# A change to a kernel

A Trainium2 kernel in Tile. Each change is traced through the code before it is run; then its result is given, and at the end why.

## The inputs

From the reference program:

~~~python
D_MODEL = 1024
BATCH = 1
SEQ = 1024
DEPTH = 2
GRID_W = 64
CTX_LEN = 256
N_EVEN = (DEPTH + 1) // 2
N_ODD = DEPTH // 2
EPS = 1e-6
CONV_W = 4
LRU_WIDTH = D_MODEL // 2
LRU_BLOCKS = 8
LRU_BLOCK = LRU_WIDTH // LRU_BLOCKS
LRU_C = 8.0
RET_HEADS = 4
RET_DK = D_MODEL // 16
RET_DV = D_MODEL // 8
RET_CHUNK = 128
ROPE_BASE = 10000.0
HG_HEADS = 4
HG_DK = D_MODEL // 8
HG_DV = D_MODEL // 8
GDN_HEADS = 4
GDN_DK = D_MODEL // 8
GDN_DV = D_MODEL // 8
LIN_CHUNK = 64
D_FF = 4 * D_MODEL
EV_SIZES = (LRU_WIDTH, LRU_WIDTH, RET_HEADS * RET_DK, RET_HEADS * RET_DK, RET_HEADS * RET_DV, RET_HEADS * RET_DV)
OD_SIZES = (HG_HEADS * HG_DK, HG_HEADS * HG_DK, HG_HEADS * HG_DK, HG_HEADS * HG_DV, HG_HEADS * HG_DV,
            GDN_HEADS * GDN_DK, GDN_HEADS * GDN_DK, GDN_HEADS * GDN_DV, GDN_HEADS * GDN_DV, 2 * GDN_HEADS, 2 * GDN_HEADS)
EV_IN = sum(EV_SIZES)
OD_IN = sum(OD_SIZES)
MIX_WIDTH = LRU_WIDTH + RET_HEADS * RET_DV
F32 = jnp.float32
~~~

## The kernel

This version passes the check below. Parts that the changes do not touch are left out, as marked.

~~~python
from contextlib import ExitStack
from itertools import chain
import numpy as np
import concourse.bass as bass
import concourse.tile as tile
from concourse import mybir
from concourse._compat import with_exitstack
F32 = mybir.dt.float32
F32R = mybir.dt.float32r
U8 = mybir.dt.uint8
BF16 = mybir.dt.bfloat16
AF = mybir.ActivationFunctionType
ALU = mybir.AluOpType
MUL, ADD, SUB, MAX = ALU.mult, ALU.add, ALU.subtract, ALU.max
D = 1024
NC_ = 256
NL = 1024
T = NC_ + NL
KT = D // 128
EPS = 1e-6
PADW = T + 6
LATP = NC_ + 3
ALL_CH = ((NC_, 512), (NC_ + 512, 512), (0, NC_))
OUT_CH = ((0, NC_), (NC_, 512), (NC_ + 512, 512))
LAT_CH = ((NC_, 512), (NC_ + 512, 512))
NQ = 16
PRE = 8
class Ctx:
    pass
# ... lines 30 to 36 stand in the diff
    K.wr = ctx.enter_context(tpool(K, "wr", 2))
    K.wp = ctx.enter_context(tpool(K, "wp", 2))
    K.pmm = ctx.enter_context(tc.tile_pool(name="pmm", bufs=4, space=PS))
    K.psm = ctx.enter_context(tc.tile_pool(name="psm", bufs=4, space=PS))
    K.dram = ctx.enter_context(tc.tile_pool(name="dram", bufs=1, space=bass.MemoryType.DRAM))
    cm = K.const.tile([128, 6, 128], F32, name="cm")
    nc.sync.dma_start(out=cm, in_=A["cm"])
    K.ident, K.ones, K.GT, K.LE, K.LT, K.GE = (cm[:, i, :] for i in range(6))
    K.mhalf = K.const.tile([128, 8], F32, name="mhalf")
    nc.vector.memset(K.mhalf, -0.5)
    K.adab = K.const.tile([128, 2, 48], F32, name="adab")
    nc.sync.dma_start(out=K.adab, in_=A["adab"])
    K.gn = K.const.tile([128, 5, KT], F32, name="gn")
    nc.sync.dma_start(out=K.gn, in_=A["gn"])
    K.mod = [K.const.tile([128, 48, 2], F32, name=f"mod{l}") for l in range(2)]
    K.modA = [K.const.tile([128, 2, KT, 2], F32, name=f"modA{l}") for l in range(2)]
    K.ydr = [[K.dram.tile([128, T], F32, name=f"ydr{l}{k}") for k in range(8)] for l in range(2)]
    K.xdr = K.dram.tile([128, KT, NL], F32, name="xdr")
    K.sdr = [[K.dram.tile([128, 4, 512], F32, name=f"sdr{w}{q}") for q in range(NQ)] for w in range(2)]
    K.hop = {p: [K.dram.tile([128, 512], F32, name=f"hop{p}{q}") for q in range(NQ)] for p in range(1, 8)}
    K.p1dr = [K.dram.tile([128, 512], F32, name=f"p1dr{q}") for q in range(PRE)]
    return K
def load_c(K, pool, tmp):
    nc = K.nc
    s = pool.tile([128, 2, D], F32, name="sbc")
    t = pool.tile([128, D], BF16, name="sdummy")
    for w in range(2):
        nc.sync.dma_start(out=s[:, w, :], in_=K.A["cvec"][w:w + 1, :].to_broadcast([128, D]))
        for o in (0, 512):
            th = tmp.tile([128, 512], F32, name="nt", tag="nt", bufs=2)
            nc.scalar.activation(out=th, in_=s[:, w, o:o + 512], func=AF.Sigmoid)
            nc.vector.tensor_tensor(s[:, w, o:o + 512], s[:, w, o:o + 512], th, MUL)
    return s, t
def ada_tile(K, l, ft, sd, which):
    nc = K.nc
    s, dummy = sd
    raw = K.wr.tile([128, KT, 128], F32, name="raw", tag="raw")
    nc.sync.dma_start(out=raw, in_=K.A["adaT"][l, ft].rearrange("p (k c) -> p k c", c=128))
    r = raw.rearrange("p k c -> p (k c)")
    for w in which:
        nc.vector.scalar_tensor_tensor(
            out=dummy, in0=r, scalar=1.0, in1=s[:, w, :], op0=MUL, op1=MUL,
            accum_out=K.mod[l][:, ft, w:w + 1])
def ada_steps(K, l, m, sd, which=(0, 1)):
    nc = K.nc
    for ft in range(m * 8, m * 8 + 8):
        ada_tile(K, l, ft, sd, which)
        if ft == m * 8 + 7:
            w0, w1 = which[0], which[-1] + 1
            md = K.mod[l][:, m * 8:m * 8 + 8, w0:w1]
            nc.vector.tensor_tensor(
                md, md, K.adab[:, l, m * 8:m * 8 + 8].unsqueeze(2).to_broadcast([128, 8, w1 - w0]), ADD)
            if m in (1, 4):
                g = K.gn[:, 2 * l + (m == 4), :].unsqueeze(2).to_broadcast([128, 8, w1 - w0])
                nc.vector.scalar_tensor_tensor(
                    out=K.modA[l][:, int(m == 4), :, w0:w1], in0=md, scalar=1.0, in1=g, op0=ADD, op1=MUL)
        yield
def ada_rows(K, pool, sT, f0):
    nc = K.nc
    ps = K.psm.tile([128, 512], F32, name="sm", tag="sm")
    for g in range(0, KT, 2):
        raw = pool.tile([128, 2, 512], F32, name="adr", tag="adr", bufs=5)
        nc.sync.dma_start(out=raw, in_=K.A["adaw0"][:, g:g + 2, f0 * 128:f0 * 128 + 512])
        for k in range(g, g + 2):
            nc.tensor.matmul(ps[:2, :], sT[:, k, :], raw[:, k - g, :], start=(k == 0), stop=(k == KT - 1))
    row = pool.tile([2, 512], F32, name="adro", tag="adro", bufs=2)
    nc.scalar.activation(out=row, in_=ps[:2, :], func=AF.Copy)
    return row
def ada_cols(K, row, f0):
    nc = K.nc
    pt = K.psm.tile([128, 512], F32, name="sm", tag="sm")
    for i in range(4):
        nc.tensor.transpose(pt[:, 2 * i:2 * i + 2], row[:, i * 128:(i + 1) * 128], K.ident[:2, :2])
    md = K.mod[0][:, f0:f0 + 4, :]
    nc.vector.tensor_tensor(md, pt[:, 0:8].rearrange("p (f w) -> p f w", w=2),
                            K.adab[:, 0, f0:f0 + 4].unsqueeze(2).to_broadcast([128, 4, 2]), ADD)
    if f0 >= 8:
# ... lines 114 to 136 stand in the diff
            self.q.append(wprep(self.K, self.srcs[self.i]))
            self.i += 1
    def get(self):
        w = self.q.pop(0)
        self.fill()
# ... lines 142 to 148 stand in the diff
    out = K.pmm.tile([128, 512], F32, name="mm", tag="mm")[:M, :n]
    for k in range(kn):
        h, lo = H[k][:, c0:c0 + n], L[k][:, c0:c0 + n]
        nc.tensor.matmul(out, w[:, 0, k, :], h, start=(k == 0), stop=False)
        nc.tensor.matmul(out, w[:, 0, k, :], lo, start=False, stop=False)
        nc.tensor.matmul(out, w[:, 1, k, :], h, start=False, stop=(k == kn - 1))
    return out
def rstd_steps(K, pool, xt, c0, n, ready=lambda: KT, evac=True, order=tuple(range(KT)), nb=2):
    nc = K.nc
    while not ready():
        yield
    acc = pool.tile([128, 512], F32, name="nacc", tag="nacc", bufs=nb)
    nc.scalar.activation(out=acc[:, :n], in_=xt[order[0]][:, c0:c0 + n], func=AF.Square)
    for i in range(1, KT):
        d = order[i]
        while ready() <= i:
            yield
        sq = pool.tile([128, 512], F32, name="nsq", tag="nsq", bufs=2)
        nc.scalar.activation(out=sq[:, :n], in_=xt[d][:, c0:c0 + n], func=AF.Square)
        nc.vector.tensor_tensor(acc[:, :n], acc[:, :n], sq[:, :n], ADD)
        yield
    m = n // 128
    ms = K.psm.tile([128, 512], F32, name="sm", tag="sm")
    for c in range(m):
        nc.tensor.matmul(ms[:, c:c + 1], acc[:, c * 128:(c + 1) * 128], K.ones[:, 0:1], start=True, stop=True)
    v = pool.tile([128, 4], F32, name="nv", tag="nv", bufs=2)
    nc.vector.tensor_scalar(out=v[:, :m], in0=ms[:, :m], scalar1=1.0 / D, scalar2=EPS, op0=MUL, op1=ADD)
    nc.gpsimd.tensor_tensor(v[:, :m], v[:, :m], K.mhalf[:, :m], ALU.pow)
    yield
    pb = K.psm.tile([128, 512], F32, name="sm", tag="sm")
    for c in range(m):
        nc.tensor.transpose(pb[:, c * 128:(c + 1) * 128], v[:, c:c + 1].to_broadcast([128, 128]), K.ident)
    if not evac:
        return pb
    rs = pool.tile([128, 512], F32, name="nrs", tag="nrs", bufs=nb)
    nc.scalar.activation(out=rs[:, :n], in_=pb[:, :n], func=AF.Copy)
    return rs
def rstd_cols(K, pool, xt, c0, n):
    g = rstd_steps(K, pool, xt, c0, n)
    while True:
        try:
            next(g)
        except StopIteration as e:
            return e.value
def norm_apply(K, pool, xt, c0, n, sA, sB, H, L, o0, rs, d):
    nc = K.nc
    if True:
# ... lines 196 to 199 left out
        nc.vector.scalar_tensor_tensor(
            out=L[d][:, o0:o0 + n], in0=t[:, :n], scalar=sB(d), in1=H[d][:, o0:o0 + n].bitcast(F32),
            op0=ADD, op1=SUB)
# ... lines 203 to 207 left out
        K.HL = ([K.big.tile([128, T], F32R, name="hH", tag="hH") for _ in range(KT)],
                [K.big.tile([128, T], F32R, name="hL", tag="hL") for _ in range(KT)])
    return K.HL
def seg_copy_pad(K, dst, ps, c0, n):
    o = 2 + c0 if c0 < NC_ else LATP + 2 + c0 - NC_
    K.nc.scalar.activation(out=dst[:, o:o + n], in_=ps, func=AF.Copy)
# ... lines 214 to 218 left out
def conv(K, xp, out, w, b, lo=0, hi=PADW - 3):
    nc = K.nc
    n = hi - lo
    if b is None:
        nc.vector.tensor_scalar(out=out[:, lo:hi], in0=xp[:, lo:hi], scalar1=w(0), scalar2=None, op0=MUL)
    else:
        nc.vector.tensor_scalar(out=out[:, lo:hi], in0=xp[:, lo:hi], scalar1=w(0), scalar2=b, op0=MUL, op1=ADD)
    for i in range(1, 4):
        nc.vector.scalar_tensor_tensor(
            out=out[:, lo:hi], in0=xp[:, lo + i:hi + i], scalar=w(i), in1=out[:, lo:hi], op0=MUL, op1=ADD)
def lru_params(K, pool):
    nc, A = K.nc, K.A
# ... lines 231 to 248 left out
def softplus(K, pool, out, y, shape, tag):
    nc = K.nc
    e = pool.tile(shape, F32, name="spe", tag=tag + "spe")
    s = pool.tile(shape, F32, name="sps", tag=tag + "sps")
    q = pool.tile(shape, F32, name="spq", tag=tag + "spq")
# ... lines 254 to 265 left out
def lru_tile(K, pool, P, j, xp, G):
    nc = K.nc
    NP = PADW - 3
# ... lines 269 to 274 left out
    for d in range(2):
        ri = [pool.tile([128, NP], F32, name=f"lri{g}", tag=f"lri{g}", bufs=1) for g in range(2)]
        for g in range(2):
            for c0, n in segs:
                ps = K.psm.tile([128, 512], F32, name="sm", tag="sm")
                nc.tensor.matmul(ps[:, :n], wab[:, d, g, :], u[:, c0:c0 + n], start=True, stop=True)
                nc.scalar.activation(out=ri[g][:, c0:c0 + n], in_=ps[:, :n], func=AF.Sigmoid,
                                     bias=P.gb[:, d, g, j:j + 1])
        a, v = ri
# ... lines 284 to 302 left out
        hs.append(h)
    hf, hb = hs
    for o, p0, n in ((0, 0, NC_), (NC_, LATP, NL)):
        nc.vector.tensor_tensor(hf[:, p0:p0 + n], hf[:, p0:p0 + n], hb[:, p0:p0 + n], ADD)
        nc.vector.tensor_tensor(G[:, o:o + n], hf[:, p0:p0 + n], G[:, o:o + n], MUL)
    nc.sync.dma_start(out=K.ydr[0][j], in_=G[:, :T])
def tok_major(K, src, o_of_chunk, dst, nch, evac):
    nc = K.nc
    for g in range(0, nch, 4):
        m = min(4, nch - g)
        ps = K.psm.tile([128, 512], F32, name="sm", tag="sm")
        for c in range(m):
            o = o_of_chunk(g + c)
            nc.tensor.transpose(ps[:, c * 128:(c + 1) * 128], src[:, o:o + 128], K.ident)
        evac(g, m, ps)
def ret_params(K, pool):
    nc, A = K.nc, K.A
# ... lines 320 to 360 left out
def ret_pair(K, pool, P, p, q, k, v):
# ... lines 362 to 364 left out
    for hh in range(2):
# ... lines 366 to 368 left out
        for g, m in CH_GROUPS:
# ... lines 370 to 372 left out
            src = ps[:, :m * 128].rearrange("p (c f) -> p c f", f=128)[:, :, r0:r0 + 64]
            for d in range(2):
                nc.vector.tensor_scalar(out=kd[:, g:g + m, d, :], in0=src, scalar1=P.kd[:, h, d:d + 1],
                                        scalar2=None, op0=MUL)
        vt = pool.tile([128, 10, 128], F32, name="rvt", tag="rvt", bufs=1)
        for g, m in CH_GROUPS:
# ... lines 379 to 381 left out
            nc.scalar.activation(out=vt[:, g:g + m, :], in_=ps[:, :m * 128], func=AF.Copy)
# ... lines 383 to 389 left out
        ordf = list(range(10))
        ordb = [1, 0, 9, 8, 7, 6, 5, 4, 3, 2]
        for g, m in CH_GROUPS:
# ... lines 393 to 398 left out
            nc.scalar.activation(out=snap[0:64, g + 1:g + 1 + nf, :], in_=ps3[0:64, :nf, :], func=AF.Copy)
            if g == 0:
                nc.scalar.activation(out=snap[64:128, 9, :], in_=ps3[64:128, 0, :], func=AF.Copy)
                nc.scalar.activation(out=snap[64:128, 0, :], in_=ps3[64:128, 1, :], func=AF.Copy)
            else:
                lo = 1 if g == 2 else 0
                nc.scalar.activation(out=snap[64:128, g + lo - 1:g + m - 1, :], in_=ps3[64:128, lo:m, :], func=AF.Copy)
# ... lines 406 to 409 left out
        for g, m in CH_GROUPS:
# ... lines 411 to 423 left out
            st = pool.tile([128, 4, 6], F32, name="rst", tag="rst", bufs=2)
            mv = pool.tile([128, 4, 2], F32, name="rmv", tag="rmv", bufs=2)
            for c in range(m):
                nc.vector.bn_stats(out=st[:, c, :], in_=po[:, c * 128:(c + 1) * 128])
                nc.vector.bn_aggr(out=mv[:, c, :], in_=st[:, c, :])
# ... lines 429 to 432 left out
            for c in range(m):
                nc.vector.tensor_scalar(out=on[:, c, :], in0=po[:, c * 128:(c + 1) * 128], scalar1=mv[:, c, 0:1],
                                        scalar2=rs[:, c:c + 1], op0=SUB, op1=MUL)
# ... lines 436 to 440 left out
    nc = K.nc
    nc.scalar.activation(out=dst[:, o:o + n], in_=ps, func=AF.Sigmoid)
    nc.vector.tensor_tensor(dst[:, o:o + n], dst[:, o:o + n], ps, MUL)
def copy_evac(K, dst, ps, o, n):
    K.nc.scalar.activation(out=dst[:, o:o + n], in_=ps, func=AF.Copy)
def acc_x(K, l, m, d, xt, ps, c0, n):
    wi = 1 if c0 < NC_ else 0
    with K.tc.high_priority(offset=100):
        K.nc.vector.scalar_tensor_tensor(out=xt[d][:, c0:c0 + n], in0=ps, scalar=K.mod[l][:, 8 * m + d, wi:wi + 1],
                                     in1=xt[d][:, c0:c0 + n], op0=MUL, op1=ADD)
    K.nacc += 1
    tick(K)
def gemm2(K, l, m, ws, rhs, xt, c0, n):
    nc = K.nc
    for d in range(KT):
        ps = K.pmm.tile([128, 512], F32, name="mm", tag="mm")
        o = ps[:, :n]
        last = len(ws) - 1
        for f, w in enumerate(ws):
            gH, gL = (t[:, c0:c0 + n] for t in rhs[f])
            nc.tensor.matmul(o, w[:, 0, d, :], gH, start=(f == 0), stop=False)
            nc.tensor.matmul(o, w[:, 0, d, :], gL, start=False, stop=False)
            nc.tensor.matmul(o, w[:, 1, d, :], gH, start=False, stop=(f == last))
        acc_x(K, l, m, d, xt, o, c0, n)
def to_hl(K, y, k, c0, n, o=None):
    nc = K.nc
    H, L = hl_tiles(K)
    o = c0 if o is None else o
    nc.scalar.activation(out=H[k][:, c0:c0 + n], in_=y[:, o:o + n], func=AF.Copy)
    nc.vector.tensor_tensor(L[k][:, c0:c0 + n], y[:, o:o + n], H[k][:, c0:c0 + n].bitcast(F32), SUB)
def out_proj(K, npool, l, xt, groups):
    H, L = hl_tiles(K)
    ws = WStream(K, [K.A["wout"][l, d] for d in range(KT)] * len(groups), K.wx)
    for i, chs in enumerate(groups):
        ws.side = int(i == 0)
        for d in range(KT):
            w = ws.get()
            for c0, n in chs:
                acc_x(K, l, 2, d, xt, gemm(K, w, H, L, c0, n), c0, n)
        drain(K)
        queue(K, len(chs) * 5 // 2, *(norm_steps(K, npool, l, 1, xt, c0, n) for c0, n in chs))
def mlp_up(K, pool, w, H, L, gH, gL, c0, n):
    nc = K.nc
    ps = gemm(K, w, H, L, c0, n)
    r = pool.tile([128, 512], F32, name="gr", tag="gr", bufs=2)
# ... lines 486 to 492 stand in the diff
    H, L = hl_tiles(K)
    NB = 16
    A = K.A
    def srcs(b):
        return [A["w1"][l, 2 * b], A["w1"][l, 2 * b + 1], A["w2"][l, 2 * b], A["w2"][l, 2 * b + 1]]
    seq = [(0, chunks[:n0]), (0, chunks[n0:])] + [(b, chunks) for b in range(1, NB - 2)]
    seq += [(b, chs) for chs in tail for b in (NB - 2, NB - 1)]
    ws = WStream(K, [w for b, _ in seq for w in srcs(b)], K.wx)
    hid = [(pool.tile([128, T], F32R, name=f"gH{f}"), pool.tile([128, T], F32R, name=f"gL{f}")) for f in range(2)]
    for i, (b, chs) in enumerate(seq):
        if i == 1:
            drain(K)
        ws.side = int(i > 1)
        for f in range(2):
            w = ws.get()
            for c0, n in chs:
                mlp_up(K, pool, w, H, L, hid[f][0], hid[f][1], c0, n)
                tick(K)
        w2 = [ws.get(), ws.get()]
        for c0, n in chs:
            if b == NB - 1 and c0 + n == T:
                K.nacc = 0
                queue(K, 3, urgent(K, after(c0, n, lambda: K.nacc)))
            gemm2(K, l, 5, w2, hid, xt, c0, n)
            if b == NB - 1 and c0 + n < T:
                queue(K, 2, after(c0, n, lambda: KT))
    drain(K)
class Shifted:
    def __init__(self, t, o):
        self.t, self.o = t, o
    def __getitem__(self, ix):
        p, c = ix
        return self.t[p, c.start - self.o:c.stop - self.o]
def tpool(K, name, bufs=1, side=None):
    return K.tc.tile_pool(name=name, bufs=bufs, side=side, reuse_waits="tile")
class scope:
    def __init__(self, K, name, npx, nw):
        self.K, self.name, self.npx, self.nw = K, name, npx, nw
    def __enter__(self):
        K = self.K
        self.st = ExitStack()
        K.px = self.st.enter_context(tpool(K, "px" + self.name, self.npx))
        K.wx = self.st.enter_context(tpool(K, "wx" + self.name, 1)) if self.nw > 2 else None
    def __exit__(self, *a):
        self.st.close()
def norm_steps(K, pool, l, half, xt, c0, n, ready=lambda: KT):
    H, L = hl_tiles(K)
# ... lines 540 to 545 left out
def urgent(K, g):
    while True:
        with K.tc.high_priority(offset=300):
            if next(g, g) is g:
                return
        yield
def queue(K, rate, *gens):
    K.rate, K.bg = rate, chain(K.bg, *gens)
def tick(K):
    for _ in range(K.rate):
        next(K.bg, None)
def drain(K):
    for _ in K.bg:
# ... lines 559 to 562 left out
def layer0_in(K, e0, dbg):
    nc, A = K.nc, K.A
    H, L = hl_tiles(K)
    apool = e0.enter_context(tpool(K, "ada"))
    K.sr = e0.enter_context(tpool(K, "sr", 2))
    with tpool(K, "n0") as np_:
# ... lines 569 to 574 left out
        def load(c0, n):
            for d in range(KT):
                nc.sync.dma_start(out=xt[d][:, c0:c0 + n], in_=A["xT"][:, d, c0:c0 + n])
# ... lines 578 to 588 left out
        load(*ALL_CH[0])
# ... lines 590 to 592 left out
        load(*ALL_CH[1])
# ... lines 594 to 599 left out
        ws = WStream(K, [A["evw"][f] for f in order], K.wx)
        ada_cols(K, q4, 4)
        load(*ALL_CH[2])
# ... lines 603 to 607 left out
        todo = [(0, m, (0, 1)) for m in (2, 3, 4, 5)]
        todo += [(1, m, (0, 1) if m < 2 else (0,)) for m in (1, 0, 2, 3, 4, 5)]
        K.side = chain.from_iterable(ada_steps(K, l, m, sd, wh) for l, m, wh in todo)
    if dbg == "h0":
        return H, L
    with tpool(K, "t1") as p1:
        P = lru_params(K, p1)
        for j in range(4):
            ws.side = 3 * (j > 0)
# ... lines 617 to 619 left out
            wx, wg = ws.get(), ws.get()
            for c0, n in ALL_CH:
                seg_copy_pad(K, xp, gemm(K, wx, H, L, c0, n), c0, n)
                nc.scalar.activation(out=G[:, c0:c0 + n], in_=gemm(K, wg, H, L, c0, n), func=AF.Gelu_apprx_tanh)
            lru_tile(K, p1, P, j, xp, G)
    with tpool(K, "t2") as p2:
        P = ret_params(K, p2)
        os_ = []
        for p in range(2):
            ws.side = 1
            ts = []
            for i in range(4):
                t = K.px.tile([128, PADW], F32, name="px", tag="px")
                w = ws.get()
                for c0, n in ALL_CH:
                    copy_evac(K, t, gemm(K, w, H, L, c0, n), c0, n)
                ts.append(t)
# ... lines 637 to 639 left out
        ws.side = 0
        for h in range(4):
            z = K.px.tile([128, PADW], F32, name="px", tag="px")
            w = ws.get()
# ... lines 644 to 646 left out
            ys.append(z)
# ... lines 648 to 653 left out
    K.side2 = wsum_steps(K, 1)
# ... lines 655 to 657 left out
        for c0, n in OUT_CH:
# ... lines 659 to 665 left out
    with tpool(K, "t4") as p4:
# ... lines 667 to 675 left out
        for _ in chain(K.side, K.side2):
# ... lines 677 to 679 left out
    nc, A = K.nc, K.A
# ... lines 681 to 695 left out
def gdn_gates(K, pool, tmp, P, H, L):
    nc, A = K.nc, K.A
    raw = tmp.tile([128, KT, 16], F32, name="graw")
    nc.sync.dma_start(out=raw, in_=A["odg"])
    w = tmp.tile([128, 2, KT, 16], F32R, name="gw")
    nc.scalar.activation(out=w[:, 0], in_=raw, func=AF.Copy)
    nc.vector.tensor_tensor(w[:, 1], raw, w[:, 0].bitcast(F32), SUB)
    gt = tmp.tile([16, T], F32, name="ggt")
    for c0, n in ALL_CH:
        copy_evac(K, gt, gemm(K, w, H, L, c0, n, M=16), c0, n)
# ... lines 706 to 741 left out
def conv_silu(K, pool, xp, cw, lo, hi):
    nc = K.nc
    u = pool.tile([128, PADW - 3], F32, name="cu", tag="cu", bufs=1)
    conv(K, xp, u, cw, None, lo, hi)
    for o in range(lo, hi, 512):
        e = min(hi, o + 512)
        nc.scalar.activation(out=xp[:, o:e], in_=u[:, o:e], func=AF.Sigmoid)
        nc.vector.tensor_tensor(xp[:, o:e], u[:, o:e], xp[:, o:e], MUL)
def gdn_spill(K, h, slot, g, m, src):
    K.nc.sync.dma_start(out=K.rec[h][g:g + m, :, slot, :].rearrange("c p t -> p c t"), in_=src)
def gdn_stage1(K, pool, P, h, q, k):
# ... lines 753 to 757 left out
    NP = PADW - 3
    spill = lambda slot, g, m, src: gdn_spill(K, h, slot, g, m, src)
# ... lines 760 to 762 left out
    for g, m in CH_GROUPS:
# ... lines 764 to 769 left out
        st = pool.tile([128, 4, 128], F32, name="gst", tag="gst", bufs=2)
        nc.scalar.activation(out=st[:, :m, :], in_=v3(ps, m), func=AF.Copy)
        spill(2, g, m, st[:, :m, :])
# ... lines 773 to 787 left out
    for g, m in CH_GROUPS:
        Ds = []
        for d, (lhs, msk) in enumerate(((K.GT, K.LE), (K.LT, K.GE))):
# ... lines 791 to 797 left out
            Ds.append(Dd)
        if g >= 2:
# ... lines 800 to 803 left out
            for d in range(2):
                st = pool.tile([128, 4, 128], F32, name="gst", tag="gst", bufs=2)
                nc.vector.tensor_tensor(st[:, :m], v3(ps, m), Ds[d][:, :m], MUL)
                spill(5 + 2 * d, g, m, st[:, :m])
# ... lines 808 to 825 left out
        for b in range(4):
            r = slice(32 * b, 32 * b + 32)
            nc.scalar.activation(out=Wd[r, g:g + m], in_=Wn[r, :m, r], func=AF.Copy)
# ... lines 829 to 852 left out
def gdn_values(K, pool, P, h, v, lr):
    nc = K.nc
    ri = pool.tile([128, 10], F32, name="gri", tag="gri", bufs=2)
    nc.scalar.activation(out=ri, in_=lr, func=AF.Sqrt)
# ... lines 857 to 859 left out
    for g, m in CH_GROUPS:
        ps = sm()
        st = pool.tile([128, 4, 128], F32, name="gst", tag="gst", bufs=2)
        for c in range(m):
            o = pad_chunk(g + c)
            nc.tensor.transpose(ps[:, c * 128:(c + 1) * 128], v[:, o:o + 128], K.ident)
            nc.scalar.activation(out=st[:, c], in_=ps[:, c * 128:(c + 1) * 128], func=AF.Copy, scale=ri[:, g + c:g + c + 1])
        gdn_spill(K, h, 3, g, m, st[:, :m])
def gdn_levels(K, pool, P, h):
# ... lines 869 to 874 left out
    for g, m in CH_GROUPS:
# ... lines 876 to 891 left out
        nc.scalar.activation(out=PT[:, :m], in_=v3(psT, m), func=AF.Copy)
        nc.vector.copy_predicated(PT[:, :m], B3(P.odd, m), Bt)
        nc.scalar.activation(out=Q[:, :m], in_=v3(psB, m), func=AF.Copy)
        nc.scalar.activation(out=Bt, in_=v3(psB, m), func=AF.Copy)
        nc.vector.copy_predicated(Q[:, :m], B3(P.odd, m), F)
        for lev in range(2):
            if lev == 1:
                Q, E = lv(), lv()
                nc.scalar.activation(out=E[0:64, :m], in_=F[0:64], func=AF.Copy)
                nc.scalar.activation(out=E[64:128, :m], in_=Bt[64:128], func=AF.Copy)
                nc.scalar.activation(out=Q[0:64, :m], in_=Bt[0:64], func=AF.Copy)
                nc.scalar.activation(out=Q[64:128, :m], in_=F[64:128], func=AF.Copy)
# ... lines 904 to 907 left out
                nc.scalar.activation(out=PT[:, :m], in_=v3(psT, m), func=AF.Copy)
# ... lines 909 to 923 left out
def gdn_stage2(K, pool, fpool, P, h, keep=None):
# ... lines 925 to 930 left out
    def load(h, d, i):
        c = ORD[d][i]
        t = pool.tile([128, 6, 128], F32, name="grec", tag=f"grec{d}", bufs=2)
        r = K.rec[h][c]
        if d == 0:
            nc.sync.dma_start(out=t, in_=r[:, 0:6]) if c >= 2 else (
                nc.sync.dma_start(out=t[:, 0:1], in_=r[:, 0:1]), nc.sync.dma_start(out=t[:, 2:5], in_=r[:, 2:5]))
        else:
            if c >= 2:
                nc.sync.dma_start(out=t[:, 0:4], in_=r[:, 0:4])
                nc.sync.dma_start(out=t[:, 4:6], in_=r[:, 6:8])
            else:
                nc.sync.dma_start(out=t[:, 0:1], in_=r[:, 0:1])
                nc.sync.dma_start(out=t[:, 2:4], in_=r[:, 2:4])
                nc.sync.dma_start(out=t[:, 4:5], in_=r[:, 6:7])
        return t
    recs = {(h, d): load(h, d, 0) for h, d in chains}
    for i in range(10):
        for h, d in chains:
            R = recs[h, d]
            if i < 9:
                recs[h, d] = load(h, d, i + 1)
# ... lines 953 to 966 left out
            if i < 9:
                nc.scalar.activation(out=w2, in_=ps[:, 1], func=AF.Copy, scale=P.s2[:, h, c, d:d + 1])
                nc.tensor.matmul(ps[:, 2], R[:, 2], w2, start=True, stop=True)
            if c >= 2:
# ... lines 971 to 975 left out
                if c not in seen[h]:
                    seen[h][c] = 1
                    nc.scalar.activation(out=oc, in_=ps[:, 3], func=AF.Copy, scale=P.eg[:, c, col:col + 1])
# ... lines 979 to 990 left out
            if d == 1 and i in (7, 9):
                sl, idx = (slice(1, 3), (2, 3, 4, 5)) if i == 7 else (slice(0, 4, 3), (0, 1, 6, 7))
                quad = lambda t: t.rearrange("p (a t) -> p a t", a=4)[:, sl]
                ot = yield from finish_heads(K, fpool, oacc[h].rearrange("p (a b) t -> p a b t", b=2)[:, sl],
                                  lambda c: oacc[h][:, idx[c]], 1.0 / 128,
                                  P.eq[:, h].rearrange("p (a b) -> p a b", b=2)[:, sl],
                                  None if keep is not None else quad(K.ydr[1][4 + h][:, NC_:T]), quad(K.zdr[h]),
                                  3 if keep is None else 4)
                if keep is not None:
                    keep.append((ot, sl))
            yield
def finish_heads(K, pool, o4, oc, sc, bias4, dst, zsrc=None, nb=3):
# ... lines 1003 to 1005 left out
    if zsrc is not None:
# ... lines 1007 to 1013 left out
    if bias4 is None:
# ... lines 1015 to 1018 left out
    on = pool.tile([128, 2, 2, 128], F32, name="fon", tag="s2k", bufs=nb)
# ... lines 1020 to 1024 left out
    if zsrc is None:
        ot = fot()
        nc.scalar.activation(out=ot, in_=pt, func=AF.Copy)
    else:
        nc.vector.tensor_tensor(ot, ot, pt, MUL)
    if dst is not None:
        nc.sync.dma_start(out=dst, in_=pair(ot, 256))
    return ot
def gla_params(K, pool):
    nc, A = K.nc, K.A
    P = Ctx()
    lo = pool.tile([128, 8], F32, name="hlo")
    nc.gpsimd.dma_start(out=lo, in_=A["hlb"])
    e = pool.tile([128, 8], F32, name="hle")
    nc.vector.tensor_tensor(e, lo, lo, SUB)
# ... lines 1040 to 1045 left out
    nc.vector.tensor_tensor(P.lb, e, e, SUB)
# ... lines 1047 to 1054 left out
def gla_head(K, pool, P, h, q, sf, sb, v, late):
# ... lines 1056 to 1059 left out
    for g, m in CH_GROUPS:
# ... lines 1061 to 1064 left out
        nc.scalar.activation(out=vt[:, g:g + m, :], in_=v3(ps, m), func=AF.Copy)
# ... lines 1066 to 1070 left out
    for d, src in enumerate((sf, sb)):
        nc.vector.tensor_scalar(out=src[:, :T], in0=src[:, :T], scalar1=P.om[:, 4 * d + h:4 * d + h + 1],
                                scalar2=P.lb[:, 4 * d + h:4 * d + h + 1], op0=MUL, op1=ADD)
    def group(g, m):
# ... lines 1075 to 1078 left out
        F = [src[:, t0:t0 + n] for src in (sf, sb)]
# ... lines 1080 to 1082 left out
        if lat:
            Qd = pool.tile([128, 2, 512], F32, name="hQ", tag="hQ", bufs=2)
            X.append(Qd)
# ... lines 1086 to 1095 left out
            nc.scalar.activation(out=sc, in_=v3(ps, m), func=AF.Copy)
            scs[g] = sc
        s = 1
        for lev in range(7):
            if lat:
# ... lines 1101 to 1105 left out
                nc.scalar.activation(out=km.rearrange("p (n e s) -> p n e s", e=2, s=s), in_=mix(Kd, 0, n), func=AF.Copy)
# ... lines 1107 to 1123 left out
        for c0 in range(0, m, 2):
# ... lines 1125 to 1130 left out
            nc.scalar.activation(out=kt, in_=v3(ps, 4), func=AF.Copy)
            kts.append((c0, kt))
        for c0, kt in kts:
# ... lines 1134 to 1138 left out
            nc.scalar.activation(out=incs[:, :, g + c0:g + c0 + 2, :].rearrange("p d c v -> p c d v"),
                                 in_=ps.rearrange("p (c d v) -> p c d v", c=2, d=2), func=AF.Copy)
# ... lines 1141 to 1151 left out
    for g, m in CH_GROUPS[1:]:
# ... lines 1153 to 1162 left out
        next(f)
        late.append(f)
def drive(*gens):
    gens = list(gens)
    while gens:
        for g in list(gens):
            if next(g, gens) is gens:
# ... lines 1170 to 1172 left out
def z_tile(K, pool, w, k, tag, bufs):
    H, L = hl_tiles(K)
    for c0, n in LAT_CH:
        zt = pool.tile([128, 512], F32, name="zt", tag=tag, bufs=bufs)
        silu_evac(K, zt, gemm(K, w, H, L, c0, n), 0, n)
        K.nc.sync.dma_start(out=K.zdr[k][:, c0 - NC_:c0 - NC_ + n], in_=zt)
def layer1(K, dbg, out):
    nc, tc, A = K.nc, K.tc, K.A
    H, L = hl_tiles(K)
    K.sc0.__exit__()
    K.rec = [K.dram.tile([10, 128, 8, 128], F32, name=f"rec{h}") for h in range(4)]
    K.sysd = [K.dram.tile([2, 128, 10, 32], F32, name=f"sysd{h}") for h in range(4)]
    K.sysr = [K.dram.tile([80, 32, 32], F32, name=f"sysr{h}") for h in range(4)]
    K.wdr = [K.dram.tile([128, 10, 128], F32, name=f"wdr{h}") for h in range(4)]
    K.zdr = [K.dram.tile([128, NL], F32, name=f"zdr{h}") for h in range(4)]
    with scope(K, "b", 6, 2), tpool(K, "gp") as gp:
# ... lines 1189 to 1192 left out
        with tpool(K, "wx1") as K.wx, ExitStack() as e1:
            order = [f + h for h in range(4) for f in (24, 20, 28, 32)]
            ws = WStream(K, [A["odw"][f] for f in order], K.wx)
            def pre(*which):
                ts = []
                for i in which:
# ... lines 1199 to 1204 left out
                    ts.append((t, ws.get(), i))
# ... lines 1206 to 1210 left out
            for h in range(4):
# ... lines 1212 to 1223 left out
                z_tile(K, p1, ws.get(), h, "gst", 2)
        order = [f + h for h in range(4) for f in (12, 4, 8, 0)] + [16, 17, 18, 19]
        ws = WStream(K, [A["odw"][f] for f in order], ahead=1)
        with tpool(K, "g2", side="right") as p2:
# ... lines 1228 to 1233 left out
            for h in range(4):
                v, sf, sb, q = (npx() for _ in range(4))
                w = ws.get()
# ... lines 1237 to 1239 left out
                for t in (sf, sb):
                    w = ws.get()
                    for c0, n in ALL_CH:
                        nc.scalar.activation(out=t[:, c0:c0 + n], in_=gemm(K, w, H, L, c0, n), func=AF.Sigmoid)
                w = ws.get()
# ... lines 1245 to 1253 left out
                for _ in gla:
                    ns2 += RS2
                    while ns2 >= 1:
                        ns2 -= 1
                        next(s2, None)
            flush()
            for _ in s2:
                pass
        xs = ExitStack()
        xpool = xs.enter_context(tpool(K, "xl", side="right"))
        xt = [Shifted(xpool.tile([128, NL], F32, name=f"xl{d}"), NC_) for d in range(KT)]
        p3 = es.enter_context(tpool(K, "g3"))
        keep = []
        for _ in gdn_stage2(K, p2s, p3, P, 3, keep):
            pass
        ys = []
        for k in range(4):
            z = npx()
            w = ws.get()
            for c0, n in LAT_CH:
                silu_evac(K, z, gemm(K, w, H, L, c0, n), c0, n)
            o = npx()
            nc.gpsimd.dma_start(out=o[:, NC_:T], in_=K.ydr[1][k][:, NC_:T])
            nc.vector.tensor_tensor(z[:, NC_:T], z[:, NC_:T], o[:, NC_:T], MUL)
            ys.append((k, z))
        for k in (4, 5, 6):
            o = npx()
            nc.gpsimd.dma_start(out=o[:, NC_:T], in_=K.ydr[1][k][:, NC_:T])
            ys.append((k, o))
        for c0, n in LAT_CH:
            for k, y in ys:
                to_hl(K, y, k, c0, n)
        if dbg == "y1":
            for k, y in ys:
                nc.sync.dma_start(out=K.ydr[1][k][:, NC_:T], in_=y[:, NC_:T])
        wo = lambda c: [A["wout"][1, d] for d in range(KT)]
        ws = WStream(K, wo(0) + [A["wout"][1, :, :, 7, :].rearrange("d p c -> p d c")] + wo(1))
        for c0, n in LAT_CH:
            for d in range(KT):
                nc.gpsimd.dma_start(out=xt[d][:, c0:c0 + n], in_=K.xdr[:, d, c0 - NC_:c0 - NC_ + n])
        c0, n = LAT_CH[0]
        for d in range(KT):
            acc_x(K, 1, 2, d, xt, gemm(K, ws.get(), H, L, c0, n, kn=7), c0, n)
        for ot, sl in keep:
            quad = lambda t: t[:, NC_:T].rearrange("p (a t) -> p a t", a=4)[:, sl]
            o3 = ot.rearrange("p (a t) -> p a t", a=2)
            if dbg == "y1":
                nc.sync.dma_start(out=quad(K.ydr[1][7]), in_=o3)
            nc.scalar.activation(out=quad(H[7]), in_=o3, func=AF.Copy)
            nc.vector.tensor_tensor(quad(L[7]), o3, quad(H[7]).bitcast(F32), SUB)
        es.close()
    if dbg in ("y1", "gla"):
        xs.close()
# ... lines 1307 to 1318 stand in the diff
            c0, n = LAT_CH[1]
# ... lines 1320 to 1335 stand in the diff
    with tpool(K, "xm") as xp_, tpool(K, "wx8", 2) as wx8, tpool(K, "n8") as np_:
        xt = [Shifted(xp_.tile([128, NL], F32, name=f"xm{d}"), NC_) for d in range(KT)]
        down(K, 1, xt, wx8, rx, lambda c0, n, ready, order: final(K, np_, xt, out, c0, n, ready, order))
# ... lines 1339 to 1345 stand in the diff
            src = K.A[("w1", "w2")[i]][l, 2 * q + f].rearrange("p (s k) c -> p s k c", s=2)[:, :, 2 * hf:2 * hf + 2]
            nc.gpsimd.dma_start(out=raw[:, 4 * f:4 * f + 4].rearrange("p (s k) c -> p s k c", s=2), in_=src)
        return raw
    raw = load(*todo[0])
    yield
    for n, (i, q, hf) in enumerate(todo):
        b = [raw[:, 2 * j:2 * j + 2] for j in range(4)]
        a11, a12, a21, a22 = b if i == 0 else (b[0], b[2], b[1], b[3])
        tt = nc.vector.tensor_tensor
        tt(a22, a21, a22, ADD)
        tt(a21, a11, a21, SUB)
        tt(a11, a22, a11, SUB)
        tt(a12, a12, a11, SUB)
        nc.gpsimd.dma_start(out=K.sdr[i][q][:, :, 256 * hf:256 * hf + 256],
                            in_=raw.rearrange("p (j k) c -> p j (k c)", j=4))
        if n + 1 < len(todo):
            raw = load(*todo[n + 1])
        yield
def up_ops(K, pool):
    H, L = hl_tiles(K)
    t0, t1 = ((c0, c0 + n) for c0, n in LAT_CH)
    cut = lambda k, t: (H[k][:, t[0]:t[1]], L[k][:, t[0]:t[1]])
    ops = {1: [cut(k, t0) for k in range(4)], 2: [cut(k + 4, t0) for k in range(4)],
           3: [cut(k + 4, t1) for k in range(4)], 5: [cut(k, t1) for k in range(4)]}
    for p in (4, 6, 7):
        ops[p] = [tuple(pool.tile([128, 512], F32R, name=f"to{p}{k}{i}") for i in range(2)) for k in range(4)]
    return ops
def split(K, x, op, b=None):
    nc = K.nc
    h, lo = op
    if b is None:
        nc.scalar.activation(out=h, in_=x, func=AF.Copy)
        nc.vector.tensor_tensor(lo, x, h.bitcast(F32), SUB)
    else:
        nc.scalar.activation(out=h, in_=x, func=AF.Identity, bias=b)
        nc.vector.scalar_tensor_tensor(out=lo, in0=x, scalar=b, in1=h.bitcast(F32), op0=ADD, op1=SUB)
def st_norm(K, pool, l, xt, ci, ops):
    nc = K.nc
    c0, n = LAT_CH[ci]
    sA, sB = norm_args(K, l, 1, 0)
    for d in range(KT):
        nc.gpsimd.dma_start(out=K.xdr[:, d, c0 - NC_:c0 - NC_ + n], in_=xt[d][:, c0:c0 + n])
    rs = yield from rstd_steps(K, pool, xt, c0, n, nb=1)
    yield
    x = lambda d, i: xt[d][:, LAT_CH[i][0]:LAT_CH[i][0] + n]
# ... lines 1391 to 1400 left out
    nc.vector.tensor_tensor(df, m[:, 4:8], m[:, 0:4], SUB)
    for j in range(4):
        x11, x12, x21, x22 = x(j, 0), x(j, 1), x(j + 4, 0), x(j + 4, 1)
        stt = lambda out, a, s, b: nc.vector.scalar_tensor_tensor(out=out, in0=a, scalar=s, in1=b, op0=ADD, op1=SUB)
        scale(j)
        nc.vector.tensor_tensor(x11, x12, x11, SUB)
# ... lines 1407 to 1421 left out
def up_prod(K, ps, w, half, op, first, last):
    nc = K.nc
    for k in range(4):
        h, lo = op[k]
        i = 4 * half + k
        nc.tensor.matmul(ps, w[:, 0, i, :], h, start=(first and k == 0), stop=False, skip_group_check=True)
        nc.tensor.matmul(ps, w[:, 0, i, :], lo, start=False, stop=False, skip_group_check=True)
        nc.tensor.matmul(ps, w[:, 1, i, :], h, start=False, stop=(last and k == 3), skip_group_check=True)
    tick(K)
def mm_tile(K):
    return K.pmm.tile([128, 512], F32, name="mm", tag="mm")
def sq_relu(K, dst, src):
    nc = K.nc
    nc.scalar.activation(out=dst, in_=src, func=AF.Relu)
    nc.scalar.activation(out=dst, in_=dst, func=AF.Square)
def first_pair(K, pool, w, q, ops, between=lambda p1: None):
# ... lines 1438 to 1440 left out
    p1 = pool.tile([128, 512], F32, name="sp1", tag="sp1", bufs=2)
    nc.scalar.activation(out=p1, in_=b1, func=AF.Copy)
    between(p1)
    up_prod(K, b1, w, 1, ops[2], False, True)
    h11 = pool.tile([128, 512], F32, name="sh11", tag="sh11", bufs=2)
# ... lines 1446 to 1450 left out
    K.nc.gpsimd.dma_start(out=K.p1dr[q], in_=p1)
def up_quad(K, pool, ws, q, ops):
    nc = K.nc
    til = lambda nm, b: pool.tile([128, 512], F32, name=nm, tag=nm, bufs=b)
    tt = nc.vector.tensor_tensor
# ... lines 1456 to 1458 left out
    def p6(p1):
        nonlocal b2, w
        w = ws.get()
        b2 = mm_tile(K)
        up_prod(K, b2, w, 0, ops[6], True, False)
        tt(u2, b2, p1, ADD)
    def p5():
        nonlocal w3, b3
        w3 = ws.get()
        b3 = mm_tile(K)
        up_prod(K, b3, w3, 0, ops[5], True, False)
    w, w3 = None, None
    if q < PRE:
        p1, h11 = til("sp1", 2), til("sh11", 2)
        nc.sync.dma_start(out=p1, in_=K.p1dr[q])
        nc.sync.dma_start(out=h11, in_=K.hop[1][q])
        p6(p1)
        p5()
        up_prod(K, b2, w, 1, ops[7], False, False)
        tt(u3, b2, p1, ADD)
        tt(h22, b3, u3, ADD)
        b4 = mm_tile(K)
        up_prod(K, b4, ws.get(), 0, ops[3], True, True)
        tt(u2, b3, u2, ADD)
        tt(h12, b4, u2, ADD)
        up_prod(K, b2, w3, 1, ops[4], False, True)
        tt(h21, b2, p1, ADD)
    else:
        p1, h11 = first_pair(K, pool, ws.get(), q, ops, p6)
        up_prod(K, b2, w, 1, ops[7], False, False)
        tt(u3, b2, p1, ADD)
        p5()
        tt(h22, b3, u3, ADD)
        up_prod(K, b2, w3, 1, ops[4], False, True)
        tt(h21, b2, p1, ADD)
        up_prod(K, b3, ws.get(), 0, ops[3], False, True)
        tt(h12, b3, u2, ADD)
    for h in (h22, h21, h12):
        sq_relu(K, h, h)
    t1, t2, t3, t4 = (til(f"st{i}", 1) for i in range(1, 5))
    tt(t1, h12, h11, SUB)
    tt(t3, h22, h12, SUB)
    tt(t2, h22, t1, SUB)
    tt(t4, h21, t2, SUB)
    for p, t in ((2, h21), (3, h22), (5, t1), (7, t3), (6, t2), (4, t4)):
        nc.gpsimd.dma_start(out=K.hop[p][q], in_=t)
def down(K, l, xt, wx, rx, after):
    nc, A = K.nc, K.A
    w2 = A["w2"]
    order = (1, 6, 2, 7, 5, 4, 3)
    def wop(p, q):
        s = lambda i: K.sdr[1][q][:, i].rearrange("p (k c) -> p k c", c=128)
        return {1: lambda: w2[l, 2 * q][:, 0:4], 2: lambda: w2[l, 2 * q + 1][:, 0:4],
                4: lambda: w2[l, 2 * q + 1][:, 4:8], 6: lambda: s(0), 7: lambda: s(1), 3: lambda: s(2),
# ... lines 1513 to 1520 stand in the diff
    (a0, n), (a1, _) = LAT_CH
    bank = {}
    def acc(key, d0, c0):
        for d in range(4):
            acc_x(K, l, 5, d0 + d, xt, bank[key][d], c0, n)
    for p in order:
        key = "B" if p in (6, 7, 4) else "A"
        if p in (1, 6, 5):
            bank[key] = [mm_tile(K) if key == "A" else K.psm.tile([128, 512], F32, name="sm", tag="sm")
                         for _ in range(4)]
        if p == 3:
            queue(K, 1, after(a0, n, lambda: KT, tuple(range(KT))))
        for q in range(NQ):
            w = ws.get()
            rh, rl = (w[:, i, 4:8].rearrange("p k c -> p (k c)") for i in range(2))
            for d in range(4):
                o = bank[key][d]
                nc.tensor.matmul(o, w[:, 0, d, :], rh, start=(p in (1, 6, 5) and q == 0), stop=False, skip_group_check=True)
                nc.tensor.matmul(o, w[:, 0, d, :], rl, start=False, stop=False, skip_group_check=True)
                nc.tensor.matmul(o, w[:, 1, d, :], rh, start=False, stop=(p in (2, 4, 3) and q == NQ - 1),
                                 skip_group_check=True)
            tick(K)
        if p == 1:
            for d0, c0 in ((0, a1), (4, a1), (4, a0)):
                acc("A", d0, c0)
        elif p == 6:
            acc("B", 0, a1)
        elif p == 2:
            acc("A", 0, a0)
        elif p == 7:
            acc("B", 4, a1)
        elif p == 5:
            acc("A", 4, a1)
        elif p == 4:
            acc("B", 4, a0)
        else:
            drain(K)
            K.nacc = 4
            queue(K, 3, urgent(K, after(a1, n, lambda: K.nacc, (4, 5, 6, 7, 0, 1, 2, 3))))
            acc("A", 0, a1)
            drain(K)
def final(K, pool, xt, out, c0, n, ready, order=tuple(range(KT))):
    nc = K.nc
    rs = yield from rstd_steps(K, pool, xt, c0, n, ready, False, order)
    for d in order:
# ... lines 1566 to 1570 left out
def hybrid_kernel(ctx, tc, A, out, dbg=None, D_=None):
    K = setup(ctx, tc, A)
    nc = K.nc
    K.sc0 = scope(K, "a", 8, 3)
# ... lines 1575 to 1591 left out
    if dbg == "h0":
        H, L = r
# ... lines 1594 to 1602 left out
    else:
        layer1(K, dbg, out)
        if dbg == "g1":
            for h in range(4):
                for sl in range(8):
                    lo = 2 if sl in (1, 5, 7) else 0
                    nc.sync.dma_start(out=D_["drec"][h, lo:, :, sl], in_=K.rec[h][lo:, :, sl])
# ... lines 1610 to 1615 left out
def kernel(**inputs):
# ... lines 1617 to 1620 left out
    aps = {n: nc.dram_tensor(n, a.shape, F32, kind="ExternalInput").ap() for n, a in arrays.items()}
# ... lines 1622 to 1627 left out
def host_arrays(I):
    f4 = np.float32
    I = {k: np.asarray(v) for k, v in I.items()}
    A = {}
# ... lines 1632 to 1640 left out
    def ftiles(w):
        k, f = w.shape
        return w.reshape(k // 128, 128, f // 128, 128).transpose(2, 1, 0, 3)
    A["wout"] = np.stack([ftiles(I["mix_w_out"][l]) for l in range(2)])
    A["w1"] = np.stack([ftiles(I["mlp_w1"][l]) for l in range(2)])
# ... lines 1646 to 1672 left out
    for lev in range(7):
        w = 1 << lev
        hm.append((l_ // (2 * w) == i_ // (2 * w)) & (l_ // w != i_ // w))
# ... lines 1676 to 1692 left out
~~~

## The check

Each version is built for the chip and then run in the instruction-level simulator with its race detector on. The run must end, and the outputs must be finite and agree with the reference within bounds. A version can fail by a data race, a semaphore race, a deadlock, NaN or inf, wrong values, a read of memory that it has not written, or a refusal by the build. The simulator fills memory that was never written with NaN and refuses most reads of bytes that still belong to an earlier tile. Tile gives a tile its slot at its first write; tiles of one tag take their slots in the order in which the code first writes them, while other ready work may be reordered; a deadlock over slots is found when the kernel is built. The race detector takes semaphore waits and drains, with what follows from them, as order. Queue order serves between TensorE's matmuls and transposes, except in the row-tile case below; on another engine it does not order a compute instruction's write after an earlier compute instruction's read, whatever the distance. It also counts as data races, when nothing orders them, two engines on one PSUM bank and 32-partition quadrant, reads included; two matmuls from different row tiles of one tiling mode into one bank and quadrant; and two Pool instructions in which different Q7 cores both read or both write the same 16 partitions, the cores being counted from each operand's start partition. A wait on an engine's compute instruction covers its earlier compute instructions. Most reads of SBUF or PSUM bytes last written under another tensor's name are refused, padding included.

## Change 1, to the kernel above

~~~diff
--- before.py
+++ after.py
@@ -30,7 +30,7 @@
 def setup(ctx, tc, A):
     K = Ctx()
     nc = K.nc = tc.nc
-    K.tc, K.A, K.side, K.side2, K.bg, K.rate, K.nacc = tc, A, iter(()), iter(()), iter(()), 0, 0
+    K.tc, K.A, K.side, K.side2, K.bg, K.rate, K.nacc, K.last = tc, A, iter(()), iter(()), iter(()), 0, 0, None
     PS = bass.MemoryType.PSUM
     K.const = ctx.enter_context(tc.tile_pool(name="const", bufs=1))
     K.big = ctx.enter_context(tc.tile_pool(name="big", bufs=8))
@@ -114,23 +114,47 @@
         nc.vector.scalar_tensor_tensor(
             out=K.modA[0][:, 0, f0 - 8:f0 - 4, :], in0=md, scalar=1.0,
             in1=K.gn[:, 0, f0 - 8:f0 - 4].unsqueeze(2).to_broadcast([128, 4, 2]), op0=ADD, op1=MUL)
+def rawt(K):
+    t = K.rl[K.ri % len(K.rl)].tile([128, KT, 128], F32, name="raw", tag="raw")
+    K.ri += 1
+    return t
 def wprep(K, src):
     nc = K.nc
-    pool, rp = K.wl[K.wi % len(K.wl)], K.rl[K.wi % len(K.rl)]
+    pool = K.wl[K.wi % len(K.wl)]
     K.wi += 1
-    raw = rp.tile([128, KT, 128], F32, name="raw", tag="raw")
-    parts = src if isinstance(src, list) else [(0, KT, src)]
-    for lo, hi, ap in parts:
-        nc.sync.dma_start(out=raw[:, lo:hi], in_=ap)
-    n = parts[-1][1]
+    if callable(src):
+        raw = src()
+    else:
+        parts = src if isinstance(src, list) else [(0, KT, src)]
+        raw = rawt(K)[:, :parts[-1][1]]
+        for lo, hi, ap in parts:
+            nc.sync.dma_start(out=raw[:, lo:hi], in_=ap)
+    n = raw.shape[1]
     w = pool.tile([128, 2, KT, 128], F32R, name="w", tag="w")
-    nc.scalar.activation(out=w[:, 0, :n], in_=raw[:, :n], func=AF.Copy)
-    nc.vector.tensor_tensor(w[:, 1, :n], raw[:, :n], w[:, 0, :n].bitcast(F32), SUB)
+    nc.scalar.activation(out=w[:, 0, :n], in_=raw, func=AF.Copy)
+    nc.vector.tensor_tensor(w[:, 1, :n], raw, w[:, 0, :n].bitcast(F32), SUB)
     return w
+def quad_srcs(K, l, q, first):
+    st = {}
+    tt = K.nc.vector.tensor_tensor
+    def load(f):
+        st[f] = rawt(K)
+        K.nc.sync.dma_start(out=st[f], in_=K.A["w1"][l, 2 * q + f])
+        return st[f]
+    def sums():
+        a = st[0] if first else load(0)
+        b = load(1)
+        s = rawt(K)
+        tt(s[:, 4:8], a[:, 0:4], b[:, 0:4], SUB)
+        tt(b[:, 0:4], b[:, 0:4], b[:, 4:8], ADD)
+        tt(s[:, 0:4], b[:, 0:4], a[:, 0:4], SUB)
+        tt(a[:, 4:8], a[:, 4:8], s[:, 0:4], SUB)
+        return s
+    return ([lambda: load(0)] if first else []) + [sums, lambda: st[1], lambda: st[0][:, 4:8]]
 class WStream:
-    def __init__(self, K, srcs, *extra, ahead=2):
+    def __init__(self, K, srcs, *extra, ahead=2, raws=()):
         self.K, self.srcs, self.ahead, self.side = K, list(srcs), ahead, 0
-        self.q, self.i, K.wi, K.wl, K.rl = [], 0, 0, [K.wp, K.wp, *extra], [K.wr]
+        self.q, self.i, K.wi, K.ri, K.wl, K.rl = [], 0, 0, 0, [K.wp, K.wp, *extra], [K.wr, K.wr, *raws]
         self.fill()
     def fill(self):
         while self.i < len(self.srcs) and len(self.q) < self.ahead:
@@ -142,7 +166,9 @@
         for _ in range(self.side):
             with self.K.tc.high_priority(offset=-30):
                 next(self.K.side, None)
-                next(self.K.side2, None)
+                if self.K.last is not None:
+                    with self.K.tc.issue_after(self.K.last):
+                        next(self.K.side2, None)
         return w
 def gemm(K, w, H, L, c0, n, M=128, kn=KT):
     nc = K.nc
@@ -486,7 +512,7 @@
     nc.scalar.activation(out=r[:, :n], in_=ps, func=AF.Relu)
     nc.scalar.activation(out=r[:, :n], in_=r[:, :n], func=AF.Square)
     nc.scalar.activation(out=gH[:, c0:c0 + n], in_=r[:, :n], func=AF.Copy)
-    nc.vector.tensor_tensor(gL[:, c0:c0 + n], r[:, :n], gH[:, c0:c0 + n].bitcast(F32), SUB)
+    K.last = nc.vector.tensor_tensor(gL[:, c0:c0 + n], r[:, :n], gH[:, c0:c0 + n].bitcast(F32), SUB).ins
 def mlp(K, pool, l, xt, chunks, n0, tail, rate, after):
     nc = K.nc
     K.rate = rate
@@ -1307,12 +1333,6 @@
         return
     with tpool(K, "top") as tp:
         ops = up_ops(K, tp)
-        src = [A["w1"][1, 2 * q] for q in range(PRE)]
-        for q in range(NQ):
-            a, b = A["w1"][1, 2 * q], A["w1"][1, 2 * q + 1]
-            blk = lambda i: K.sdr[0][q][:, i].rearrange("p (k c) -> p k c", c=128)
-            src += [] if q < PRE else [a]
-            src += [[(0, 4, blk(0)), (4, 8, blk(2))], [(0, 4, blk(3)), (4, 8, b[:, 4:8])], [(0, 4, blk(1))]]
         with tpool(K, "n6") as np_, tpool(K, "pre") as pp:
             gemm2(K, 1, 2, [ws.get()], [(H[7], L[7])], xt, c0, n)
             queue(K, 3, st_norm(K, np_, 1, xt, 0, ops))
@@ -1320,16 +1340,15 @@
             for d in range(KT):
                 acc_x(K, 1, 2, d, xt, gemm(K, ws.get(), H, L, c0, n), c0, n)
             drain(K)
-            ws = WStream(K, src)
+            ws = WStream(K, [A["w1"][1, 2 * q] for q in range(PRE)])
             queue(K, 2, st_norm(K, np_, 1, xt, 1, ops))
             for q in range(PRE):
                 first_quad(K, pp, ws.get(), q, ops)
             drain(K)
         xs.close()
         K.wx = xs.enter_context(tpool(K, "wx7", side="right"))
-        K.wl.append(K.wx)
         rx = xs.enter_context(tpool(K, "rx7", 2, side="right"))
-        K.rl += [K.wr, rx, rx]
+        ws = WStream(K, [s for q in range(NQ) for s in quad_srcs(K, 1, q, q >= PRE)], K.wx, raws=(rx, rx))
         with tpool(K, "hid") as hp:
             for q in range(NQ):
                 up_quad(K, hp, ws, q, ops)
@@ -1339,7 +1358,7 @@
     xs.close()
 def wsum_steps(K, l):
     nc = K.nc
-    todo = [(i, q, hf) for q in range(NQ) for i in range(2) for hf in range(2)]
+    todo = [(1, q, hf) for q in range(NQ) for hf in range(2)]
     def load(i, q, hf):
         raw = K.sr.tile([128, KT, 128], F32, name="sraw", tag="sraw")
         for f in range(2):
@@ -1513,8 +1532,7 @@
                 5: lambda: s(3)}[p]()
     src = [[(0, 4, wop(p, q)), (4, 8, K.hop[p][q].rearrange("p (k c) -> p k c", c=128))]
            for p in order for q in range(NQ)]
-    ws = WStream(K, src, K.wx, wx, wx, ahead=3)
-    K.rl = [K.wr, K.wr, rx, rx]
+    ws = WStream(K, src, K.wx, wx, wx, ahead=3, raws=(rx, rx))
     for c0, n in LAT_CH:
         for d in range(KT):
             nc.sync.dma_start(out=xt[d][:, c0:c0 + n], in_=K.xdr[:, d, c0 - NC_:c0 - NC_ + n])
~~~

### Trace

1. The diff, hunk by hunk.
- `setup`: adds `K.last = None`.
- `rawt` is new: it takes a `raw` tile from `K.rl[K.ri % len(K.rl)]`. `wprep` takes a callable, a list or an AP, and sets `n = raw.shape[1]`.
- `quad_srcs` is new: DVE sums over whole w1 tiles in SBUF.
- `WStream`: new `raws` argument, `K.ri` reset, `K.rl = [wr, wr, *raws]`.
- `get`: `side2` advances only when `K.last` is set, under `issue_after`.
- `mlp_up`: records `.ins` of the DVE write of gL.
- `layer1`: the `K.sdr[0]` sources go. A PRE stream of 8 sources and then a second stream for `up_quad` replace the single one.
- `wsum_steps`: only i=1, 32 items instead of 64.
- `down`: `raws=(rx, rx)` replaces a late assignment to `K.rl`.

2. Do the new sums equal the old blocks? Let a = w1[2q] with halves a0, a1, and b = w1[2q+1] with halves b0, b1.
Old `load` gives raw blocks (a0, a1, b0, b1). The line `a11, a12, a21, a22 = b if i == 0 else ...` keeps that order for i=0, so a12 = a1 and a21 = b0. The updates then give a22 = b0+b1, a21 = a0-b0, a11 = b0+b1-a0 and a12 = a1-(b0+b1-a0).
Storage order j is a11, a12, a21, a22. Old weights were therefore (blk0, blk2) = (b0+b1-a0, a0-b0), (blk3, b1) = (b0+b1, b1), and blk1 = a1-(b0+b1-a0).

3. The new sequence:
- `tt(s[:, 4:8], a[:, 0:4], b[:, 0:4], SUB)` gives a0-b0, with b0 still original.
- `tt(b[:, 0:4], b[:, 0:4], b[:, 4:8], ADD)` gives b0+b1.
- `tt(s[:, 0:4], b[:, 0:4], a[:, 0:4], SUB)` gives b0+b1-a0.
- `tt(a[:, 4:8], a[:, 4:8], s[:, 0:4], SUB)` gives a1-(b0+b1-a0).

The sources returned are s, then b, then a[:, 4:8], matching all three old weights, each with the same operation order in fp32. Suspected swapped roles of a12 and a21 do not occur. In-place operands coincide exactly, so no shifted overlap arises, which is the case the Trainium skill's VectorE page warns about.

4. Order of sources against gets. For q=0..7 the list is [sums, b, a-high], and `up_quad` gets three: p6 (ops 6, then 7), p5 (ops 5, then 4) and a half for ops 3. For q=8..15 the list is [load a, sums, b, a-high], and gets are `first_pair`, p6, p5 and the last. Total 24+32 = 56 sources and 56 gets. PRE stream: 8 sources, 8 `first_quad` gets. No leftover and no pop from an empty list.

5. Does in-place change harm the first weight for q>=8? `wprep` reads all of `st[0]` on ACT and DVE for the first source. The later write of a[:, 4:8] is a tracked write after read on the same tile, so it waits for ACT's read. `a = st[0] if first else load(0)` finds the key, since the first callable ran first in `fill`. The `st` dict is per call, so quads do not share it.

6. Shapes. For a-high, `raw.shape[1]` is 4, so `w[:, 0, :4]` and `w[:, 1, :4]` are written. Its only user is `up_prod(..., 0, ops[3], ...)`, which reads i = 0..3. No unwritten half is read. For s, both halves are written. For lists, `rawt(K)[:, :parts[-1][1]]` gives n=8 in `down`, whose parts cover 0:4 and 4:8. Operands are fp32 SBUF starting at partition 0, legal for VectorE and with no quadrant mismatch.

7. Raw slots: wr has 2, rx has 2, and the rotation is wr, wr, rx, rx. Three tiles are taken per quad.
- q=0: a=wr, b=wr, s=rx.
- q=1 (ri 3,4,5): rx, wr, wr.
- q=2 (6,7,8): rx, rx, wr.
- q=3 (9,10,11): wr, rx, rx.
- q=4 repeats q=0, and q=15 repeats q=3 (ri 45,46,47).

Could three live tiles need one pool? At most two per pool do. Could a tile wait on a later reader? Tile 4 takes the slot of tile 0 or tile 1, last read by the third and the second `wprep` of quad 0, before quad 1's callable. Tile 7 takes that of tile 3, last read by quad 1's third `wprep`. Tile 10 takes that of tile 6 or tile 7, last read by quad 2's third and second. Every raw release is earlier in the code, so raw slots alone make no cycle.

8. Weight slots: wp, wp, wx7, three in rotation, ahead 2. At q=0, get W0 fills W2 in wx7. Get W1 in `p5` fills W3, which waits for W0's last use, `up_prod(K, b2, w, 1, ops[7], ...)`, later in the code.
Does that use need W3? It needs W0, ops[7] and bank b2, already read by `tt(u2, b2, p1, ADD)`. No.
Get W2 fills W4, which waits for `up_prod(K, b2, w3, 1, ops[4], False, True)`. That needs W1 and `tt(u3, b2, p1, ADD)`, earlier than W4; b4 takes one of four mm banks with three per quad. No.
Does the raw side add a loop? W3 holding tiles 3, 4, 5 blocks only tiles from 7 on, which belong to quad 2. None of the matmuls that free W0 reads those.
q>=8: A is live while S is fetched. That get fills a-high two ahead, and A's last matmul needs only A and ops[2]. No cycle.

9. Stream handover. The PRE stream ends with `drain(K)`, `xs.close()` and the opening of wx7 and rx; then the new stream fills W0 and W1 into wp, and a, b, s into wr, wr, rx. All previous wp and wr readers are earlier, so the waits are backward. In `down`, `K.ri` restarts at 0 while the last tiles sit in rx, rx; the first three fills take wr, wr, rx, whose old readers are all earlier. `rx` is still open: `xs.close()` stands after `down`.

10. `K.last` gate. Could sdr[1] stay unwritten? If `side2` does not advance in `out_proj`, it starts after the first `mlp_up`; `for _ in chain(K.side, K.side2):` runs the rest. All 32 items (q=0..15, hf=0,1) write columns 0:256 and 256:512 of all four blocks. `down` reads s(0..3) of `K.sdr[1]`, all covered. i=1 still takes `(b[0], b[2], b[1], b[3])` and "w2".

11. `issue_after(K.last)`: DVE instructions of a sum step are put behind an earlier gL write. Could the gL write depend on a sum step? It needs the gemm, hid tiles freed by `gemm2` and ACT's gH. None reads `sraw` or sdr, so the edge points backward only. The attribute `.ins` cannot be confirmed from printed lines, though it fits the argument that `issue_after` takes.

12. Does anything still read `K.sdr[0]`? The only printed readers were the removed `blk` and `K.sdr[1]` in `wop`. The tiles remain declared. SBUF pools are unchanged in size: rx7, wx7, sr and wr are as before, and no space sum is needed.

13. Weighing. The arithmetic agrees block by block, the counts agree, raw slots release backward and the sdr[1] writes are complete. The riskiest new access is the in-place write of a[:, 4:8] beside the earlier full read of a; it is closed by tracked dependences on one tile and by `lambda: st[0][:, 4:8]` coming last. Small remaining doubts are the `.ins` handle and slot pressure in the scheduler. The forecast is a pass.

Verdict before the run: it passes the check (chance of passing: 88 in 100).

### Result

The version passed the check. It also gave the right result on a Trainium2 chip.

## Why change 1 passed

A near version deadlocked:

~~~text
DeadlockException: Deadlock detected!
Tile raw_20896 (needed by I-20897, InstTensorTensor from kernel.py::148) is waiting for a slot of tag 'raw' (without tag= or offset=, a tile's tag is its name) of pool 'wr' (bufs=2); all of that tag's slots are held by raw_20892, raw_20894.
Tile raw_21150 (needed by I-21151, InstDMACopy from kernel.py::142) is waiting for a slot of tag 'raw' (without tag= or offset=, a tile's tag is its name) of pool 'rx7' (bufs=2); all of that tag's slots are held by raw_21032, raw_21148.
[cut]
~~~

From that version to this one:

~~~diff
--- before.py
+++ after.py
@@ -153,7 +153,7 @@
     return ([lambda: load(0)] if first else []) + [sums, lambda: st[1], lambda: st[0][:, 4:8]]
 class WStream:
-    def __init__(self, K, srcs, *extra, ahead=2):
+    def __init__(self, K, srcs, *extra, ahead=2, raws=()):
         self.K, self.srcs, self.ahead, self.side = K, list(srcs), ahead, 0
-        self.q, self.i, K.wi, K.ri, K.wl, K.rl = [], 0, 0, 0, [K.wp, K.wp, *extra], [K.wr]
+        self.q, self.i, K.wi, K.ri, K.wl, K.rl = [], 0, 0, 0, [K.wp, K.wp, *extra], [K.wr, K.wr, *raws]
         self.fill()
     def fill(self):
@@ -1334,7 +1334,4 @@
     with tpool(K, "top") as tp:
         ops = up_ops(K, tp)
-        src = [A["w1"][1, 2 * q] for q in range(PRE)]
-        for q in range(NQ):
-            src += quad_srcs(K, 1, q, q >= PRE)
         with tpool(K, "n6") as np_, tpool(K, "pre") as pp:
             gemm2(K, 1, 2, [ws.get()], [(H[7], L[7])], xt, c0, n)
@@ -1344,5 +1341,5 @@
                 acc_x(K, 1, 2, d, xt, gemm(K, ws.get(), H, L, c0, n), c0, n)
             drain(K)
-            ws = WStream(K, src)
+            ws = WStream(K, [A["w1"][1, 2 * q] for q in range(PRE)])
             queue(K, 2, st_norm(K, np_, 1, xt, 1, ops))
             for q in range(PRE):
@@ -1351,7 +1348,6 @@
         xs.close()
         K.wx = xs.enter_context(tpool(K, "wx7", side="right"))
-        K.wl.append(K.wx)
         rx = xs.enter_context(tpool(K, "rx7", 2, side="right"))
-        K.rl += [K.wr, rx, rx]
+        ws = WStream(K, [s for q in range(NQ) for s in quad_srcs(K, 1, q, q >= PRE)], K.wx, raws=(rx, rx))
         with tpool(K, "hid") as hp:
             for q in range(NQ):
@@ -1537,6 +1533,5 @@
     src = [[(0, 4, wop(p, q)), (4, 8, K.hop[p][q].rearrange("p (k c) -> p k c", c=128))]
            for p in order for q in range(NQ)]
-    ws = WStream(K, src, K.wx, wx, wx, ahead=3)
-    K.rl = [K.wr, K.wr, rx, rx]
+    ws = WStream(K, src, K.wx, wx, wx, ahead=3, raws=(rx, rx))
     for c0, n in LAT_CH:
         for d in range(KT):
~~~

The place most easily broken is `sums`, which holds three `raw` tiles at once. `a` and `b` are both live when `tt(s[:, 4:8], a[:, 0:4], b[:, 0:4], SUB)` makes the first write of `s`. Pool `wr` has two slots, so a rotation that gives all three to `wr` can never place `s`: `a` and `b` are released only by `wprep` copies that follow the sums.

The passing version builds `quad_srcs` only in a second `WStream`, made after `rx7` is open, with `raws=(rx, rx)`. Its constructor sets `[K.wr, K.wr, *raws]` before `self.fill()`, so quad 0 takes wr, wr, rx, and no later quad puts three tiles in one pool.

The near version kept one stream with `[K.wr]`. With `ahead=2`, the seventh of the eight PRE gets filled source index 8, the sums of quad 0, before `K.rl += [K.wr, rx, rx]`. Its message fits: raw_20896, needed by InstTensorTensor I-20897, waits on `wr` while raw_20892 and raw_20894 hold both slots. These are likely `s`, `a` and `b`. The `rx7` line is likely a consequence.

The slot rule comes from the code and the message. The simulator and chip runs both passed.

The trace in hindsight. Step 7 decided it, with "At most two per pool do", and step 9 placed quad 0's tiles in wr, wr, rx. Recounting the four-entry rotation for quads 0 to 3 and 15 agrees, as do the 56 sources and 56 gets.

Step 8 is false where it says "A's last matmul needs only A and ops[2]". It writes `b1`, so it also waits for the ACT read in `nc.scalar.activation(out=p1, in_=b1, func=AF.Copy)`. That read comes earlier in the code and closes no cycle.

The trace never noted that prefetch during PRE was the danger the split removes. Step 13 instead ranked the in-place write first. The result settles its two doubts, the `.ins` handle and slot pressure.

To carry over. When a weight source starts to hold several tiles of one tag at once, count its live tiles per pool under the rotation in force when prefetch runs it, not when its weight is consumed.
